# Splitting the last plain weight chunk of the second feed-forward earlier, into its own hi and lo buffers, with alternating buffers for the squares of the mix-out phase

A Trainium2 kernel in raw Bass, reviewed for correctness before it was run.

## The reference

~~~python
import math
import jax, jax.numpy as jnp
from jax import lax
import numpy as np
D_MODEL = 1024
BATCH = 1
SEQ = 512
DEPTH = 1
D_MIX = D_MODEL
D_POOL = D_MIX // 2
POOL_WINDOWS = (2, 4, 8, 16)
N_POOL_GROUPS = len(POOL_WINDOWS)
POOL_GROUP = D_POOL // N_POOL_GROUPS
D_GMLP = D_MIX - D_POOL
N_GMLP_HEADS = 8
GMLP_HEAD = D_GMLP // N_GMLP_HEADS
CHUNK = 128
D_FF = 2816
N_SUB = 3
N_MOD = 3
EPS = 1e-6
HALF_STEP = 0.5
kernel_name = "hybrid_pool_gmlp_macaron_adaln"
def rms_norm(x, g):
    xf = x.astype(jnp.float32)
    r = lax.rsqrt(jnp.mean(xf * xf, axis=-1, keepdims=True) + EPS)
    return (xf * r).astype(x.dtype) * g
def layer_norm(x, g, b):
    xf = x.astype(jnp.float32)
    mu = jnp.mean(xf, axis=-1, keepdims=True)
    var = jnp.mean(jnp.square(xf - mu), axis=-1, keepdims=True)
    return ((xf - mu) * lax.rsqrt(var + EPS)).astype(x.dtype) * g + b
def modulate(h, shift, scale):
    return h * (1.0 + scale[:, None, :]) + shift[:, None, :]
def swiglu(h, w_in, w_out):
    gu = h @ w_in
    g, u = jnp.split(gu, 2, axis=-1)
    return (jax.nn.silu(g) * u) @ w_out
def causal_multiscale_pool(xp, w_pool, pool_scale):
    B, S, _ = xp.shape
    xg = xp.reshape(B, S, N_POOL_GROUPS, POOL_GROUP)
    xf = xg.astype(jnp.float32)
    cs = jnp.cumsum(xf, axis=1)
    pos = jnp.arange(S, dtype=jnp.int32)
    outs = []
    for i, w in enumerate(POOL_WINDOWS):
        c_i = cs[:, :, i]
        c_prev = jnp.pad(c_i[:, :-w], ((0, 0), (w, 0), (0, 0)))
        cnt = jnp.minimum(pos + 1, w).astype(jnp.float32)[None, :, None]
        outs.append((c_i - c_prev) / cnt - xf[:, :, i])
    pooled = jnp.stack(outs, axis=2).astype(xp.dtype)
    mixed = jnp.einsum('bsgc,gcd->bsgd', pooled, w_pool)
    return mixed.reshape(B, S, D_POOL) * pool_scale
def chunked_spatial_gating(zb, ln_g, ln_b, w_spatial, b_spatial):
    B, S, _ = zb.shape
    z = jax.nn.gelu(zb)
    u, v = jnp.split(z, 2, axis=-1)
    v = layer_norm(v, ln_g, ln_b)
    vc = v.reshape(B, S // CHUNK, CHUNK, N_GMLP_HEADS, GMLP_HEAD)
    mask = jnp.tril(jnp.ones((CHUNK, CHUNK), dtype=bool))
    ws = jnp.where(mask[None], w_spatial, jnp.zeros((), w_spatial.dtype))
    sv = jnp.einsum('hts,bnshc->bnthc', ws, vc)
    sv = sv + jnp.transpose(b_spatial)[None, None, :, :, None]
    return u * sv.reshape(B, S, D_GMLP)
def setup_inputs(seed: int = 0) -> dict:
    key = jax.random.key(seed)
    ks = jax.random.split(key, 24)
    f32 = jnp.float32
    L, D = DEPTH, D_MODEL
    def nrm(k, shape, fan_in):
        return jax.random.normal(k, shape, f32) * (fan_in ** -0.5)
    def gain(k, shape):
        return 1.0 + 0.05 * jax.random.normal(k, shape, f32)
    return {
        "x": jax.random.normal(ks[0], (BATCH, SEQ, D), f32),
        "c": jax.random.normal(ks[1], (BATCH, D), f32),
        "w_ada": nrm(ks[2], (L, D, N_SUB * N_MOD * D), D),
        "b_ada": 0.02 * jax.random.normal(ks[3], (L, N_SUB * N_MOD * D), f32),
        "norm_ffn1_g": gain(ks[4], (L, D)),
        "ffn1_w_in": nrm(ks[5], (L, D, 2 * D_FF), D),
        "ffn1_w_out": nrm(ks[6], (L, D_FF, D), D_FF),
        "norm_mix_g": gain(ks[7], (L, D)),
        "w_mix_in": nrm(ks[8], (L, D, D_POOL + 2 * D_GMLP), D),
        "w_pool": nrm(ks[9], (L, N_POOL_GROUPS, POOL_GROUP, POOL_GROUP), POOL_GROUP),
        "pool_scale": gain(ks[10], (L, D_POOL)),
        "gmlp_ln_g": gain(ks[11], (L, D_GMLP)),
        "gmlp_ln_b": 0.02 * jax.random.normal(ks[12], (L, D_GMLP), f32),
        "w_spatial": nrm(ks[13], (L, N_GMLP_HEADS, CHUNK, CHUNK), CHUNK),
        "b_spatial": gain(ks[14], (L, N_GMLP_HEADS, CHUNK)),
        "w_mix_out": nrm(ks[15], (L, D_MIX, D), D_MIX),
        "norm_ffn2_g": gain(ks[16], (L, D)),
        "ffn2_w_in": nrm(ks[17], (L, D, 2 * D_FF), D),
        "ffn2_w_out": nrm(ks[18], (L, D_FF, D), D_FF),
        "norm_final_g": gain(ks[19], (D,)),
    }
def reference(x, c, w_ada, b_ada, norm_ffn1_g, ffn1_w_in, ffn1_w_out,
              norm_mix_g, w_mix_in, w_pool, pool_scale, gmlp_ln_g, gmlp_ln_b,
              w_spatial, b_spatial, w_mix_out, norm_ffn2_g, ffn2_w_in, ffn2_w_out,
              norm_final_g):
    B = x.shape[0]
    c_act = jax.nn.silu(c)
    for l in range(DEPTH):
        mod = (c_act @ w_ada[l] + b_ada[l]).reshape(B, N_SUB, N_MOD, D_MODEL)
        h = modulate(rms_norm(x, norm_ffn1_g[l]), mod[:, 0, 0], mod[:, 0, 1])
        x = x + HALF_STEP * mod[:, 0, 2][:, None, :] * swiglu(h, ffn1_w_in[l], ffn1_w_out[l])
        h = modulate(rms_norm(x, norm_mix_g[l]), mod[:, 1, 0], mod[:, 1, 1])
        proj = h @ w_mix_in[l]
        xa = proj[..., :D_POOL]
        zb = proj[..., D_POOL:]
        ya = causal_multiscale_pool(xa, w_pool[l], pool_scale[l])
        yb = chunked_spatial_gating(zb, gmlp_ln_g[l], gmlp_ln_b[l], w_spatial[l], b_spatial[l])
        mix = jnp.concatenate([ya, yb], axis=-1) @ w_mix_out[l]
        x = x + mod[:, 1, 2][:, None, :] * mix
        h = modulate(rms_norm(x, norm_ffn2_g[l]), mod[:, 2, 0], mod[:, 2, 1])
        x = x + HALF_STEP * mod[:, 2, 2][:, None, :] * swiglu(h, ffn2_w_in[l], ffn2_w_out[l])
    return rms_norm(x, norm_final_g)
_drawn_inputs = setup_inputs
def setup_inputs(seed=0):
    import zlib
    import numpy as np
    out = dict(_drawn_inputs(seed))
    spreads = {}
    factors = {'norm_ffn1_g': 2.728,
     'pool_scale': 2.871,
     'gmlp_ln_g': 4.97,
     'gmlp_ln_b': 27.477,
     'b_spatial': 3.495,
     'norm_ffn2_g': 3.579}
    for name, (base, spread) in spreads.items():
        noise = np.random.default_rng([zlib.crc32(name.encode()), seed]).standard_normal(out[name].shape)
        drawn = base * np.exp(spread * noise) if base else spread * noise
        out[name] = __import__('jax').numpy.asarray(drawn.astype(out[name].dtype))
    for name, factor in factors.items():
        out[name] = (out[name] * factor).astype(out[name].dtype)
    return out
~~~

## The kernel before

This version passed the check below.

Parts that the change does not touch are left out, as marked.

~~~python
from contextlib import ExitStack
import concourse.bass as bass
from concourse import mybir
P = 128
F32 = mybir.dt.float32
F32R = mybir.dt.float32r
ALU = mybir.AluOpType
ACT = mybir.ActivationFunctionType
EPS = 1e-6
HALF_STEP = 0.5
POOL_WINDOWS = (2, 4, 8, 16)
PAD = max(POOL_WINDOWS)
def build_program(nc, x, c, w_ada, b_ada, norm_ffn1_g, ffn1_w_in, ffn1_w_out, norm_mix_g, w_mix_in,
                  w_pool, pool_scale, gmlp_ln_g, gmlp_ln_b, w_spatial, b_spatial, w_mix_out,
                  norm_ffn2_g, ffn2_w_in, ffn2_w_out, norm_final_g, out):
    T, D = x.shape[1], x.shape[2]
    F = ffn1_w_out.shape[1]
    HEADS = w_spatial.shape[1]
    HC = D // 2 // HEADS
    KD, KF, KH = D // P, F // P, D // 2 // P
    NT = T // P
    NMOD = w_ada.shape[2] // P
    TILES = 2 * KD
    FULL = TILES * P
    PLAIN = (8, 2)
    UP1 = 0
    MIXIN = UP1 + PLAIN[0]
    MIXOUT = MIXIN + 2 + KD // 2
    UP2 = MIXOUT + KD // 2
    UP_AT, P_AT = (UP1, UP2), (0, PLAIN[0])
    NORM_OF = (0, 2)
    assert T == 512 and KF % 2 == 0 and D == 1024 and HEADS * HC == D // 2 and HC == 64
    FIRST = 2 * KD
    X_EVEN, X_ODD = (6, 0, 2, 4), (7, 5, 1, 3)
    FIRST_BANK = (7, 5)
    UNIT = 4 * P
    UNITS = (NMOD - FIRST) // 4
    Q = 32
    LINKS = KD + 2
    KA = KD // 2
    NQ = P // Q
    TH = T // 2
    HALVES = (slice(0, TH), slice(TH, T))
    LAST_BANK = (5, 3)
    MIX_LAST = ((2, 3), (5, 6))
    SPREAD = {1: (4, 6), 2: (4, 2)}
    def steps_of(ks, half):
        return [(k, slice(0, T) if half is None else HALVES[half], half) for k in ks]
    STEPS = {0: steps_of(range(KD), None),
             1: steps_of(range(KD // 2), 0) + steps_of(range(KD // 2), 1) + steps_of(range(KD // 2, KD), None),
             2: steps_of(range(KD), 0) + steps_of(range(KD), 1)}
    SCALED = (0, 1, 3, 4)
    HSUM_AT = ((0, HALVES[0]), (0, HALVES[1]), (KD // 2, HALVES[1]), (KD // 2, HALVES[0]))
    HSUMS = (1, 1 + KD // 2, 1 + KD, 1 + KD + KD // 2)
    HALVED = (0, 1, 2, MIXIN + 1, UP2 + 1)
    GF = KF // 2
    BL = KD // 2 * P
    SW = 7 * BL
    DN = GF * P
    D1_AT = SW - DN
    NS = tuple(KF - p for p in PLAIN)
    N0 = tuple(GF - p for p in PLAIN)
    PIECES = ((0, 2), (2, 5), (5, 7))
    EARLY, EARLY_K = (2, 4), 2 * BL // P
# ... lines 65 to 68 left out
    UP_ITEMS = tuple({up_item(f, n) for n in range(NS[f])} for f in range(2))
# ... lines 70 to 75 left out
    ADA_PLAIN = {0: (0,), 1: (1, 2), 2: (3,), 3: (4,), 4: (5, 6), 5: (7,)}
    ADA_IN = ((0, 2, 4, 6, 20, 21, 22, 23), (1, 3, 5, 7))
    HOSTED = ({down_item(0, g, m): 8 + 7 * g + n for g, ms in enumerate(((0, 1, 2, 3, 4, 5, 7), (0, 1, 2, 3, 4)))
               for n, m in enumerate(ms)},
              {down_item(1, 0, m): 24 + m for m in range(4)})
    TAKES = ((0, 2), (2, 8), (8, 12), (12, 13), (13, 14))
    assert sorted(ADA_IN[0] + ADA_IN[1] + tuple(HOSTED[0].values()) + tuple(HOSTED[1].values())) == list(range(2 * UNITS))
    def used(part, steps=KD // 2):
        return part // 2 * LINKS + part % 2 * (KD // 2) + steps
    def hosted_before(f, i):
        return sum(1 for j in HOSTED[f] if j <= i and j % 2 == i % 2)
    LONG_LAG = {1: KD * KD, 2: KD + 2}
    H_AT = {0: 0, 1: KD, 2: KD + len(STEPS[1])}
    X_AT = {0: 0, 1: KD - 1, 2: 2 * KD - 3}
    SQ_AT = {0: 0, 1: KD, 2: 2 * KD - 1}
    LAST_AT = {0: 0, 1: 2, 2: 6}
    DONE_AT = {1: 0, 2: 2, 3: 5}
    LAST_SQ = {1: (1, 2), 2: (4, 6), 3: (7, 8)}
    rows, at = {}, 0
    for name, n in (("b_ada", NMOD), ("g1", KD), ("gmix", KD), ("g2", KD), ("gfin", KD),
                    ("pool_scale", KH), ("c", KD)):
        rows[name] = at
        at += n
    NV = at
    ctx = ExitStack()
    with ctx:
        def sb(name, shape, dt=F32, scope=ctx):
            return scope.enter_context(nc.sbuf_tensor(name, shape, dt))
        def sem(name):
            return ctx.enter_context(nc.semaphore(name))
        xT = sb("xT", [P, KD, T])
        with ExitStack() as over_w:
            sw_raw = sb("sw_raw", [P, 2, SW], F32, over_w)
            sw_hi = sb("sw_hi", [P, SW], F32R, over_w)
            sw_lo_b = sb("sw_lo_b", [P, SW - D1_AT], F32R, over_w)
            ev = sb("ev", [P, 9, TH], F32, over_w)
        ada_raw = sb("ada_raw", [P, 2, KA // 2, UNIT])
        beside_w = sb("beside_w", [P, UNIT])
        w_raw2 = sb("w_raw", [P, 2, FULL])
        w_split = sb("w_split", [P, 2, 2, FULL], F32R)
        w_raw = [w_raw2[:, 0], w_raw2[:, 1]]
        w_hi = [w_split[:, 0, 0], w_split[:, 1, 0]]
        w_lo = [w_split[:, 0, 1], w_split[:, 1, 1]]
        ada_part = sb("ada_part", [P, UNITS, UNIT // Q])
        fold = sb("fold", [P, P])
        work = sb("work", [P, 5, T])
# ... lines 122 to 161 left out
        with ExitStack() as over_a:
            before_more = sb("before_more", [P, 8 * KA * TH + 2 * GF * T], F32, over_a)
            more_raw = sb("more_raw", [P, 2, KA // 2, UNIT], F32, over_a)
        with ExitStack() as over_a:
            before_xs = sb("before_xs", [P, 8 * KA * TH + GF * T + (GF - KD) * T], F32, over_a)
            xs = sb("xs", [P, KD, T], F32, over_a)
        with ExitStack() as over_a:
            before_first = sb("before_first", [P, 8 * KA * TH + KA * T], F32, over_a)
            sw_first = sb("sw_first", [P, SW], F32, over_a)
        sums_hi = sb("sums_hi", [P, 4, KA, TH], F32R)
        sums_lo = sb("sums_lo", [P, 4, KA, TH], F32R)
        b_hi = sb("b_hi", [P, GF, T], F32R)
        b_lo = sb("b_lo", [P, GF, T], F32R)
        aside = sb("aside", [P, 16])
        sw_lo_a = sb("sw_lo_a", [P, 5 * BL], F32R)
        ps = ctx.enter_context(nc.psum_tensor("ps", [P, 8, T], F32))
        SUM, MOD = 6, 7
        MOD_ODD = 5
        mv = small[:, 0:2 * NT].rearrange("p (t s) -> p t s", s=2)
        rstd_in = small[:, 8:8 + NT]
        rstd = small[:, 12:12 + NT]
        minus_half = small[:, 16:16 + NT]
        inv_count = small[:, 20:20 + PAD]
        r_tok = small[:, 36:36 + NT]
        dummy = small[:, 40:41]
# ... lines 187 to 205 left out
        mix_full = sem("mix_full")
        out_full = sem("out_full")
        consts = sem("consts")
        dve_const = sem("dve_const")
        ws_masked = sem("ws_masked")
        vec_T = sem("vec_T")
        vcol_ready = sem("vcol_ready")
        cact_ready = sem("cact_ready")
        lo_half = sem("lo_half")
        first_rows = sem("first_rows")
        first_turned = sem("first_turned")
        first_taken = sem("first_taken")
        first_gain = sem("first_gain")
        mod_ready = sem("mod_ready")
        mod_link = sem("mod_link")
        x_T = sem("x_T")
        x_sq = sem("x_sq")
        x_even = sem("x_even")
        x_odd = sem("x_odd")
# ... lines 225 to 338 left out
        def _(sp):
# ... lines 340 to 368 left out
            def load_ada(part):
                b = int(part in ADA_IN[1])
                n = ADA_IN[b].index(part)
                for s in range(2):
                    if n:
                        sp.wait_ge(ada_link, used(ADA_IN[b][n - 1], (s + 1) * KA // 2))
                    k0 = part % 2 * KA + s * KA // 2
                    sp.dma_start((ada_raw, more_raw)[b][:, s], w_ada_v[:, k0:k0 + KA // 2, ada_cols(part)])\
# ... lines 377 to 398 left out
                load_first(k)
            w_two = [w[0].rearrange("(h k p) (s n) -> p h k s n", p=P, h=2, s=2) for w in (ffn1_w_in, ffn2_w_in)]
            w_down = [w[0].rearrange("(k p) n -> p k n", p=P) for w in (ffn1_w_out, ffn2_w_out)]
            def host_free(f, i):
                if i - 2 in HOSTED[f]:
                    sp.wait_ge(ada_link, used(HOSTED[f][i - 2]))
            def sw_free(f, i, whole=True):
                if f and i == 0:
                    sp.wait_ge(y_ready, KD)
                elif i < 2:
                    sp.wait_ge(lo_ready, UP_AT[f] + PLAIN[f] - 1 + i)
                    if i:
                        sp.wait_ge(chunk_done, UP_AT[f] + PLAIN[f] - 1)
                else:
                    sp.wait_ge(sw_lo_ready[f], pieces(f, i - 1))
                    if whole:
                        host_free(f, i)
            def load_up(f, n):
                i, tile = up_item(f, n), PLAIN[f] + n
# ... lines 418 to 421 left out
                for j, h, side in ((4, 0, 1), (0, 0, 0), (1, 0, 1), (6, 1, 1), (3, 1, 0)):
                    sp.dma_start(to[:, j], w_two[f][:, h, :, side, cols]).then_inc(sw_full[f][s], 16)
            def load_down2(f, g, m):
                i = down_item(f, g, m)
# ... lines 426 to 436 left out
            for j in range(2, PLAIN[0]):
# ... lines 438 to 440 left out
                for part in {2: (0,), 3: (1,), 4: (2,), 5: (3, 4), 6: (5,), 7: (6, 7)}.get(j, ()):
                    load_ada(part)
            sp.wait_ge(ada_link, used(6))
            for n in range(N0[0]):
                load_up(0, n)
# ... lines 446 to 539 left out
        def _(act):
            def split_hi(number):
                raw, hi, lo = ring(number)
                act.wait_ge(raw_full[number % 2], number // 2 * 32 + 32)
                if number >= 2:
                    act.wait_ge(chunk_done, number - 1)
                nc.scalar.copy(hi, raw).then_inc(hi_ready, 1)
            def h_his(n, i0, i1):
                for i in range(i0, i1):
                    k, cols, half = STEPS[n][i]
# ... lines 550 to 553 left out
            def root(n, half):
                act.wait_ge(sum_done, 2 * (n - 1) + half + 1)
                c = slice(half * NT // 2, (half + 1) * NT // 2)
                nc.scalar.activation(r_tok[:, c], ps[:, MOD, c], ACT.Sqrt, bias=eps_col,
                                     scale=1.0 / D).then_inc(root_ready, 1)
            def split_hi_part(number, part):
                raw, hi, lo = ring(number)
                if part == 0:
                    act.wait_ge(raw_full[number % 2], number // 2 * 32 + 32)
                    if number == 2:
                        act.wait_ge(first_rows, 2)
                    else:
                        act.wait_ge(chunk_done, number - 1)
                c = slice(part * FULL // 2, (part + 1) * FULL // 2)
                ins = nc.scalar.copy(hi[:, c], raw[:, c])
                ins.then_inc(hi_half if part == 0 else hi_ready, 1)
            def split_hi_lead(g, half):
                act.wait_ge(raw_full[half] if half or g else lead_full, 32 if half or g else 16)
                for j in range(2):
                    ins = nc.scalar.copy(pair_view(w_hi, j)[:, g, half * KA:(half + 1) * KA, :],
                                         two_view(half)[:, g, j])
                ins.then_inc(hi_ready if half else hi_half, 1)
            def load_vec(name, v):
                n = v.shape[-1] // P
                nc.scalar.dma_start(vrow[rows[name]:rows[name] + n, :],
                                    v.rearrange("a (k p) -> (a k) p", p=P)).then_inc(vec_full, 16)
# ... lines 580 to 598 left out
            for i, k in enumerate(X_ODD):
                act.wait_ge(x_T, k + 1)
                nc.scalar.copy(xT[:, k, :], ps[:, k, :]).then_inc(x_odd, 1)
            split_hi_lead(0, 0)
            h_his(0, 0, 1)
            split_hi_lead(1, 0)
            nc.scalar.activation(dummy, ones[:, 0:1], ACT.Silu)
            h_his(0, 1, KA)
            for g in range(2):
                split_hi_lead(g, 1)
            h_his(0, KA, KD)
            for part in range(2):
                split_hi_part(2, part)
            def square(m, n):
                act.wait_ge(x_new, X_AT[n] + m + 1)
                act.wait_ge(sq_added, SQ_AT[n] + m + 1)
                nc.scalar.activation(work[:, 0, :], xT[:, m, :], ACT.Square).then_inc(sq_ready, 1)
            def square_half(m, half, n, dst):
                cols = HALVES[half]
                act.wait_ge(last_new, n)
                nc.scalar.activation(work[:, dst, cols], xT[:, m, cols], ACT.Square).then_inc(last_sq, 1)
            def copy_out_half(half):
                act.wait_ge(out_T, KD + half)
                t0 = half * NT // 2
                src = ps[:, (SUM, 4)[half], 0:TH].rearrange("p (t f) -> p t f", f=P)
                nc.scalar.copy(out_tok[:, t0:t0 + NT // 2, (KD - 1) * P:D], src).then_inc(out_copied, 1)
            def finish(half):
                t = half * NT // 2 + 1
# ... lines 627 to 630 left out
            def copy_out(m):
                act.wait_ge(out_T, m + 1)
                src = ps[:, SUM, :].rearrange("p (t f) -> p t f", t=NT)
                nc.scalar.copy(out_tok[:, :, bass.ds(m * P, P)], src).then_inc(out_copied, 1)
            def plain_silu(f, j):
                act.wait_ge(chunk_done, UP_AT[f] + j + 1)
                if P_AT[f] + j:
                    act.wait_ge(prod_ready, P_AT[f] + j)
                nc.scalar.activation(work[:, 0, :], ps[:, 2 * (j % 2), :], ACT.Silu).then_inc(silu_ready, 1)
            def plain_hi(f, j):
                act.wait_ge(prod_ready, P_AT[f] + j + 1)
                nc.scalar.copy(b_hi[:, j, :], work[:, 1, :]).then_inc(a_hi_ready, 1)
            def hsum_split(f, r):
                act.wait_ge(hsum_ready[f], HSUMS[r])
# ... lines 645 to 647 left out
            def cast_up(f, n, c):
                i = up_item(f, n)
                if i == 0:
                    act.wait_ge(chunk_done, UP_AT[f] + PLAIN[f] - 1)
                elif i - 1 in UP_ITEMS[f]:
                    act.wait_ge(sw_used[f], pieces(f, i - 1) + c + 1)
# ... lines 654 to 786 left out
            for t in range(NT):
                act.wait_ge(chunk_done, MIXIN + 2)
                nc.scalar.activation(v_tok[:, t, :], ps[:, t, :], ACT.Gelu_apprx_tanh).then_inc(v_gelu, 1)
            for q in range(2):
# ... lines 791 to 793 left out
            for q in range(2):
                act.wait_ge(chunk_done, MIXIN + 3 + q)
                for g in range(2):
                    nc.scalar.copy(xa[:, 2 * q + g, PAD:PAD + T], ps[:, (4, 5, 0, 1)[2 * q + g], :])\
                        .then_inc(xa_ready, 1)
                split_hi(MIXIN + 4 + q)
            for q in range(2):
                act.wait_ge(chunk_done, MIXIN + 5 + q)
                for g in range(2):
                    nc.scalar.activation(u_gelu[:, 2 * q + g, :], ps[:, (2, 3, 4, 5)[2 * q + g], :],
# ... lines 804 to 809 left out
                                     scale=vec("pool_scale", g)).then_inc(y_hi_ready, 1)
            split_hi(MIXOUT + 1)
            for g in range(KH):
                act.wait_ge(y32_ready, g + 1)
                nc.scalar.copy(y_hi[:, KH + g, :], pooled[:, g, :]).then_inc(y_hi_ready, 1)
            nc.scalar.activation(dummy, ones[:, 0:1], ACT.Sqrt)
            for q in range(KD // 2 - 1):
                if q < 2:
                    split_hi(MIXOUT + 2 + q)
                for m in (2 * q, 2 * q + 1):
                    square(m, 1)
            split_hi(UP2)
            act.wait_ge(sq_added, SQ_AT[2])
            square_half(KD - 2, 0, LAST_AT[1] + 1, 2)
            square_half(KD - 1, 0, LAST_AT[1] + 2, 0)
            root(2, 0)
            square_half(KD - 2, 1, LAST_AT[1] + 3, 2)
            h_his(2, 0, 3)
            square_half(KD - 1, 1, LAST_AT[1] + 4, 0)
            h_his(2, 3, 6)
            root(2, 1)
            split_hi_part(UP2 + 1, 0)
            h_his(2, 6, 8)
            split_hi_part(UP2 + 1, 1)
            h_his(2, 8, len(STEPS[2]))
            plain_silu(1, 0)
            hsum_split(1, 0)
            for c in range(3):
                cast_up(1, 0, c)
            hsum_split(1, 1)
            hsum_split(1, 2)
            plain_hi(1, 0)
            plain_silu(1, 1)
            first_group(1)
            for n in range(N0[1], NS[1]):
                up_slot(1, n)
            for m in range(KD - 1):
# ... lines 847 to 851 left out
                copy_out(m)
            act.wait_ge(sq_added, SQ_AT[2] + KD)
            for half in range(2):
                square_half(KD - 1, half, LAST_AT[2] + half + 1, 0)
# ... lines 856 to 859 left out
        def _(dve):
            def split_lo(number):
                raw, hi, lo = ring(number)
                dve.wait_ge(hi_ready, number + 1)
                nc.vector.tensor_tensor(lo, raw, hi.bitcast(F32), ALU.subtract).then_inc(lo_ready, 1)
            def split_lo_part(number, part):
                raw, hi, lo = ring(number)
                if part:
                    dve.wait_ge(hi_ready, number + 1)
                else:
                    dve.wait_ge(hi_half, HALVED.index(number) + 1)
                c = slice(part * FULL // 2, (part + 1) * FULL // 2)
                ins = nc.vector.tensor_tensor(lo[:, c], raw[:, c], hi[:, c].bitcast(F32), ALU.subtract)
                ins.then_inc(lo_ready if part else lo_half, 1)
            def split_lo_lead(g, half):
                dve.wait_ge(hi_ready if half else hi_half, g + 1)
                for j in range(2):
                    hi, lo = (pair_view(w, j)[:, g, half * KA:(half + 1) * KA, :] for w in (w_hi, w_lo))
                    ins = nc.vector.tensor_tensor(lo, two_view(half)[:, g, j], hi.bitcast(F32), ALU.subtract)
                ins.then_inc(lo_ready if half else lo_half, 1)
            def invert(n, r):
                dve.wait_ge(root_ready, n)
                nc.vector.reciprocal(r, r).then_inc(r_ready, 1)
                dve.wait_ge(r_ready, n)
# ... lines 884 to 905 left out
            def lo_step(n, i):
                k, cols, half = STEPS[n][i]
                dve.wait_ge(h_hi_ready, H_AT[n] + i + 1)
                nc.vector.scalar_tensor_tensor(
                    h_lo[:, k, cols], xs[:, k, cols] if n != 1 else work[:, SCALED[i % 4], cols],
                    mod_col(3 * n, k),
                    h_hi[:, k, cols].bitcast(F32), ALU.add, ALU.subtract).then_inc(h_ready, 1)
            def norm(n, i0, i1):
                def last_lo(i):
                    return len(STEPS[n]) - 1 if i == len(STEPS[n]) - 1 else i - (1 if i < LONG_LAG[n] else 2)
                for i in range(i0, i1):
# ... lines 917 to 939 left out
            def ada_steps(part, raw_of, full_of):
                u, k0 = part // 2, part % 2 * KA
                acc, turned = work[:, 3, :], work[:, 4, :]
                for q in range(KA):
                    k = k0 + q
                    if u or k:
                        dve.wait_ge(ada_link, u * LINKS + k)
                    full, count = full_of(q)
                    dve.wait_ge(full, count)
                    if k == 0:
                        ins = nc.vector.tensor_scalar(acc, raw_of(q), c_act[:, 0:1], None, ALU.mult)
                    else:
                        ins = nc.vector.scalar_tensor_tensor(acc, raw_of(q), c_act[:, k:k + 1], acc, ALU.mult,
                                                             ALU.add)
                    ins.then_inc(ada_link, 1)
                if part % 2:
                    dve.wait_ge(ada_link, u * LINKS + KD)
                    nc.vector.transpose(turned, acc).then_inc(ada_link, 1)
                    dve.wait_ge(ada_link, u * LINKS + (KD + 1))
                    nc.vector.reduce_sum(ada_part[:, u, :], turned.rearrange("p (b q) -> p b q", q=Q),
                                         axis=mybir.AxisListType.X).then_inc(ada_link, 1)
            def ada_own(part):
                b = int(part in ADA_IN[1])
# ... lines 963 to 966 left out
                ada_steps(HOSTED[f][i], lambda q: host_view(i % 2)[:, q, :], lambda q: (full, count))
            def update(m, n_mm, bank, gate):
                dve.wait_ge(chunk_done, n_mm)
                nc.vector.scalar_tensor_tensor(xT[:, m, :], ps[:, bank, :], gate, xT[:, m, :],
                                               ALU.mult, ALU.add).then_inc(x_new, 1)
            def update_half(m, half, bank, gate):
                cols = HALVES[half]
                nc.vector.scalar_tensor_tensor(xT[:, m, cols], ps[:, bank, cols], gate, xT[:, m, cols],
                                               ALU.mult, ALU.add).then_inc(last_new, 1)
            def add_squares(sq_n):
                dve.wait_ge(sq_ready, sq_n)
                nc.vector.tensor_tensor(work[:, 1, :], work[:, 1, :], work[:, 0, :], ALU.add)\
                    .then_inc(sq_added, 1)
            def final_gain(m):
                dve.wait_ge(x_new, X_AT[2] + m + 1)
                if m:
                    dve.wait_ge(out_T, m)
                nc.vector.tensor_scalar(work[:, 2, :], xT[:, m, :], vec("gfin", m), None, ALU.mult)\
                    .then_inc(yg_scaled, 1)
            def finish(half):
                cols, n = HALVES[half], LAST_AT[2] + half + 1
# ... lines 988 to 999 left out
            def hsum_1(f):
                nc.vector.tensor_tensor(xs[:, 0:KA, lo_half_cols], xs[:, 0:KA, lo_half_cols],
                                        xs[:, 0:KA, hi_half_cols], ALU.subtract).then_inc(hsum_ready[f], 1)
            def hsum_3(f):
                dve.wait_ge(hsum_ready[f], 1)
                for k in range(KA):
                    nc.vector.scalar_tensor_tensor(xs[:, k, hi_half_cols], xs[:, KA + k, hi_half_cols],
                                                   shift_diff[:, k:k + 1], xs[:, k, hi_half_cols],
                                                   ALU.add, ALU.subtract).then_inc(hsum_ready[f], 1)
            def hsum_2(f):
                dve.wait_ge(hsum_ready[f], 1 + KA)
                for k in range(KA):
                    nc.vector.scalar_tensor_tensor(xs[:, KA + k, hi_half_cols], xs[:, KA + k, hi_half_cols],
                                                   mod_col(3 * NORM_OF[f], KA + k), xs[:, k, lo_half_cols],
                                                   ALU.add, ALU.add).then_inc(hsum_ready[f], 1)
            def hsum_4(f):
                dve.wait_ge(hsum_ready[f], 1 + 2 * KA)
# ... lines 1017 to 1237 left out
            for m in range(KD - 1):
                if m == 0:
                    product_of(0, NS[0] - 1)
                    product_rest(0, NS[0] - 1)
                    dve.wait_ge(b_ready[0], NS[0])
                    nc.vector.memset(work[:, 1, :], 0.0).then_inc(sq_added, 1)
                rest_down(0, 1, m + 1)
                if m == KD - 2:
                    take_mod(1)
                    gains(1, "gmix", 4)
                    dve.wait_ge(mod_ready, 2)
                if down_item(0, 1, m) in HOSTED[0]:
                    ada_hosted(0, down_item(0, 1, m))
                if m == KD - 3:
                    split_lo(MIXIN)
                update_last(0, m)
                add_squares(X_AT[0] + m + 1)
            dve.wait_ge(last_done, 1)
            update_half(KD - 1, 0, LAST_BANK[0], half_gate[:, 0, KD - 1:KD])
            diagonal(2, 0, NT // 2)
            dve.wait_ge(r_spread, 2)
            norm(1, 0, 2)
            dve.wait_ge(last_done, 2)
            update_half(KD - 1, 1, LAST_BANK[1], half_gate[:, 0, KD - 1:KD])
            norm(1, 2, 4)
            diagonal(3, NT // 2, NT)
# ... lines 1264 to 1269 left out
            split_lo(MIXIN + 2)
            dve.wait_ge(h_ready, H_AT[1] + len(STEPS[1]))
            ada_own(20)
            split_lo(MIXIN + 3)
# ... lines 1274 to 1280 left out
            for t in range(NT):
                nc.vector.tensor_scalar(v_tok[:, t, :], v_tok[:, t, :], mv[:, t, 0:1], rstd[:, t:t + 1],
                                        ALU.subtract, ALU.mult).then_inc(ln_link, 1)
            dve.wait_ge(mix_full, 16 * (3 + HEADS))
            for t in range(NT):
                dve.wait_ge(ln_link, NT + t + 1)
                nc.vector.tensor_tensor(v_tok[:, t, :], v_tok[:, t, :], ln_g[:], ALU.mult).then_inc(ln_link, 1)
            for t in range(NT):
                dve.wait_ge(ln_link, 2 * NT + t + 1)
                nc.vector.tensor_tensor(v_tok[:, t, :], v_tok[:, t, :], ln_b[:], ALU.add).then_inc(vn_ready, 1)
            split_lo(MIXIN + 4)
            for g, w in enumerate(POOL_WINDOWS):
# ... lines 1293 to 1302 left out
                nc.vector.tensor_tensor(pooled[:, g, 0:w], pooled[:, g, 0:w], xa[:, g, PAD:PAD + w],
                                        ALU.subtract).then_inc(pooled_ready, 1)
            split_lo(MIXOUT)
            ada_own(21)
# ... lines 1307 to 1312 left out
            for g in range(KH):
# ... lines 1314 to 1317 left out
                b3 = bias_t[:, g:g + 1, :].to_broadcast([P, NT, P])
                nc.vector.tensor_tensor(v3, sv3, b3, ALU.add).then_inc(gate_link, 1)
                dve.wait_ge(gate_link, g + 1)
                nc.vector.tensor_tensor(pooled[:, g, :], pooled[:, g, :], u_gelu[:, g, :], ALU.mult)\
# ... lines 1322 to 1328 left out
            nc.vector.tensor_tensor(y_lo[:, KD - 1, :], pooled[:, KH - 1, :],
                                    y_hi[:, KD - 1, :].bitcast(F32), ALU.subtract).then_inc(y_ready, 1)
            nc.vector.memset(work[:, 1, :], 0.0).then_inc(sq_added, 1)
            ada_own(22)
            for q in range(KD // 2 - 1):
                if q < 2:
                    split_lo(MIXOUT + 2 + q)
                if q == 2:
                    take_mod(2)
                    gains(2, "g2", 7)
                    dve.wait_ge(mod_ready, 3)
                    shift_difference(1)
                    add_blocks(1, 0, 0, 2)
                for m in (2 * q, 2 * q + 1):
                    update(m, MIXOUT + q + 1, 2 * (q % 2) + m % 2, mod_col(5, m))
                    add_squares(X_AT[1] + m + 1)
                if q == 0:
                    ada_own(23)
            for g in range(2):
                dve.wait_ge(last_done, DONE_AT[2] + 1 + g)
                update_half(KD - 2 + g, 0, MIX_LAST[0][g], mod_col(5, KD - 2 + g))
            split_lo(UP2)
            add_blocks(1, 0, 2)
            diagonal(4, 0, NT // 2)
            dve.wait_ge(last_done, DONE_AT[2] + 3)
            update_half(KD - 2, 1, MIX_LAST[1][0], mod_col(5, KD - 2))
            dve.wait_ge(r_spread, 4)
            norm(2, 0, 3)
            dve.wait_ge(chunk_done, UP2)
            update_half(KD - 1, 1, MIX_LAST[1][1], mod_col(5, KD - 1))
            norm(2, 3, 6)
            diagonal(5, NT // 2, NT)
            norm(2, 6, 8)
            dve.wait_ge(r_spread, 5)
            norm(2, 8, len(STEPS[2]))
            dve.wait_ge(h_ready, H_AT[2] + len(STEPS[2]))
            split_lo_part(UP2 + 1, 0)
            hsum_1(1)
            split_lo_part(UP2 + 1, 1)
            plain_product(1, 0)
            hsum_rest(1, 0)
            rest_up(1, 0, 0)
            hsum_3(1)
            hsum_2(1)
            rest_up(1, 0, 1)
            hsum_rest(1, 2)
            hsum_rest(1, 1)
            hsum_4(1)
# ... lines 1377 to 1406 left out
            for m in range(KD - 1):
                if m == 0:
                    product_of(1, NS[1] - 1)
                    product_rest(1, NS[1] - 1)
                    dve.wait_ge(b_ready[1], NS[1])
                    nc.vector.memset(work[:, 1, :], 0.0).then_inc(sq_added, 1)
                rest_down(1, 1, m + 1)
                update_last(1, m)
                final_gain(m)
                add_squares(X_AT[2] + m + 1)
            for half in range(2):
                finish(half)
        @block.tensor
        def _(pe):
            def product(dst, w_h, w_l, a_h, a_l, start, stop):
                nc.tensor.matmul(dst, w_h, a_h, start=start, stop=False)
                nc.tensor.matmul(dst, w_h, a_l, start=False, stop=False)
                return nc.tensor.matmul(dst, w_l, a_h, start=False, stop=stop)
            def pair(s, number, banks, src_hi, src_lo, wait_k=None):
                pe.wait_ge(lo_ready, number + 1)
                hi, lo = pair_view(w_hi, s), pair_view(w_lo, s)
                for k in range(KD):
                    if wait_k:
                        wait_k(k)
                    for g in range(2):
                        ins = product(ps[:, banks[g], :], hi[:, g, k, :], lo[:, g, k, :],
                                      src_hi[:, k, :], src_lo[:, k, :], k == 0, k == KD - 1)
                ins.then_inc(chunk_done, 1)
            def sum_units(n):
                u0, u1 = TAKES[n]
                pe.wait_ge(ada_link, u1 * LINKS)
                pe.wait_ge(dve_const, 2 + PAD + P // Q)
                if n:
# ... lines 1440 to 1512 left out
            def first_products(j, s):
# ... lines 1514 to 1518 left out
                if j == KD - 1:
                    ins.then_inc(chunk_done, 1)
            pe.wait_ge(cact_ready, 1)
            first_rows_of(0)
# ... lines 1523 to 1545 left out
            def plain(f, j):
                number = UP_AT[f] + j
                hi, lo = (w.rearrange("p (s k n) -> p s k n", s=2, n=P) for w in ring(number)[1:])
                for g in range(2):
                    if g == 0:
                        pe.wait_ge(lo_half, HALVED.index(number) + 1)
                    else:
                        pe.wait_ge(lo_ready, number + 1)
                    for k in range(KD):
                        ins = product(ps[:, 2 * (j % 2) + g, :], hi[:, g, k, :], lo[:, g, k, :], h_hi[:, k, :],
                                      h_lo[:, k, :], k == 0, k == KD - 1)
                ins.then_inc(chunk_done, 1)
            def half_product(j, dst, src_hi, src_lo, start, stop):
                w_h, w_l = sw_block(sw_hi, j), lo_block(j)
                for k in range(KA):
                    nc.tensor.matmul(dst, w_h[:, k, :], src_hi[:, k, :], start=start and k == 0, stop=False,
                                     skip_group_check=True)
                    nc.tensor.matmul(dst, w_h[:, k, :], src_lo[:, k, :], start=False, stop=False,
                                     skip_group_check=True)
                    ins = nc.tensor.matmul(dst, w_l[:, k, :], src_hi[:, k, :], start=False,
                                           stop=stop and k == KA - 1, skip_group_check=True)
# ... lines 1567 to 1730 left out
            for q in range(KD // 2):
# ... lines 1732 to 1735 left out
                else:
                    pe.wait_ge(x_new, X_AT[1] + 2 * (q - 1))
                if q < KD // 2 - 1:
                    pair(q % 2, MIXOUT + q, (2 * (q % 2), 2 * (q % 2) + 1), y_hi, y_lo,
                         (y_block, None, units_at)[q])
            pe.wait_ge(lo_ready, UP2)
            for half in range(2):
                for g in range(2):
# ... lines 1744 to 1751 left out
                    if not (half and g):
                        ins.then_inc(last_done, 1)
            ins.then_inc(chunk_done, 1)
            pe.wait_ge(x_new, X_AT[2])
            pe.wait_ge(lo_ready, UP2 + 1)
            for half in range(2):
                for k in range(KD):
                    pe.wait_ge(h_ready, H_AT[2] + half * KD + k + 1)
                    for g in range(2):
                        ins = pair_half(0, UP2, k, g, g, half, h_hi, h_lo)
                    if half == 0 and k == 1:
                        sum_last(2, 1, (2, 0))
                    if half == 0 and k == 4:
                        spread(5, SPREAD[2][1], HALVES[1])
            ins.then_inc(chunk_done, 1)
            pe.wait_ge(prod_ready, P_AT[1])
            plain(1, 1)
            def units_beside(k, n):
                if k == GF // 2 + 1:
                    pe.wait_ge(root_ready, 5)
                    sum_units(n)
            for n in range(N0[1]):
                strassen(1, n)
            for m in range(KD):
                down2(1, 0, m, (lambda k, m=m: units_beside(k, 3 + m // 2)) if m in (1, 3) else None)
            for n in range(N0[1], NS[1]):
# ... lines 1778 to 1782 left out
            for m in range(KD - 1):
                down2(1, 1, m, lambda k, m=m: transpose_out(m - 1) if m and k == GF // 2 else None)
            pe.wait_ge(x_new, X_AT[2] + KD - 2)
            pe.wait_ge(sw_lo_ready[1], pieces(1, down_item(1, 1, KD - 1)) + 1)
            down2_half(KD - 1, 0)
# ... lines 1788 to 1792 left out
_INS = ["x", "c", "w_ada", "b_ada", "norm_ffn1_g", "ffn1_w_in", "ffn1_w_out", "norm_mix_g", "w_mix_in",
        "w_pool", "pool_scale", "gmlp_ln_g", "gmlp_ln_b", "w_spatial", "b_spatial", "w_mix_out",
        "norm_ffn2_g", "ffn2_w_in", "ffn2_w_out", "norm_final_g"]
def kernel(**inputs):
# ... lines 1797 to 1802 left out
    for name in _INS:
        a = _np.ascontiguousarray(inputs[name])
        arrays[f"in_{name}_dram"] = a
        args.append(nc.dram_tensor(f"in_{name}_dram", a.shape, _mybir.dt.from_np(a.dtype),
                                   kind="ExternalInput").ap())
    x = inputs["x"]
    args.append(nc.dram_tensor("out_dram", x.shape, _mybir.dt.from_np(_np.dtype(x.dtype)),
# ... lines 1810 to 1814 left out
~~~

## The change

The last ring chunk, `UP2 + 1`, is taken out of the `w_hi`/`w_lo` ring so that its hi/lo split can run during mix-out. `last_hi` lies over the finished `ada_raw`. The lo part is divided among `last_lo_a`, `last_lo_b` and `last_lo_c`, and a new `plain_last` reads them on the tensor engine. In the same phase, squares alternate between `work[:, 0]` and `work[:, 2]`, so ScalarE and VectorE wait for each other less often.

~~~diff
--- before.py
+++ after.py
@@ -51,9 +51,9 @@
              2: steps_of(range(KD), 0) + steps_of(range(KD), 1)}
     SCALED = (0, 1, 3, 4)
     HSUM_AT = ((0, HALVES[0]), (0, HALVES[1]), (KD // 2, HALVES[1]), (KD // 2, HALVES[0]))
     HSUMS = (1, 1 + KD // 2, 1 + KD, 1 + KD + KD // 2)
-    HALVED = (0, 1, 2, MIXIN + 1, UP2 + 1)
+    HALVED = (0, 1, 2, MIXIN + 1)
     GF = KF // 2
     BL = KD // 2 * P
     SW = 7 * BL
     DN = GF * P
@@ -89,8 +89,10 @@
     X_AT = {0: 0, 1: KD - 1, 2: 2 * KD - 3}
     SQ_AT = {0: 0, 1: KD, 2: 2 * KD - 1}
     LAST_AT = {0: 0, 1: 2, 2: 6}
     DONE_AT = {1: 0, 2: 2, 3: 5}
+    def square_at(n, m):
+        return m % 2 * 2 if n == 1 else 0
     LAST_SQ = {1: (1, 2), 2: (4, 6), 3: (7, 8)}
     rows, at = {}, 0
     for name, n in (("b_ada", NMOD), ("g1", KD), ("gmix", KD), ("g2", KD), ("gfin", KD),
                     ("pool_scale", KH), ("c", KD)):
@@ -108,8 +110,11 @@
             sw_raw = sb("sw_raw", [P, 2, SW], F32, over_w)
             sw_hi = sb("sw_hi", [P, SW], F32R, over_w)
             sw_lo_b = sb("sw_lo_b", [P, SW - D1_AT], F32R, over_w)
             ev = sb("ev", [P, 9, TH], F32, over_w)
+        with ExitStack() as over_w:
+            last_hi = sb("last_hi", [P, FULL], F32R, over_w)
+            last_lo_b = sb("last_lo_b", [P, KA * P], F32R, over_w)
         ada_raw = sb("ada_raw", [P, 2, KA // 2, UNIT])
         beside_w = sb("beside_w", [P, UNIT])
         w_raw2 = sb("w_raw", [P, 2, FULL])
         w_split = sb("w_split", [P, 2, 2, FULL], F32R)
@@ -167,14 +172,18 @@
             xs = sb("xs", [P, KD, T], F32, over_a)
         with ExitStack() as over_a:
             before_first = sb("before_first", [P, 8 * KA * TH + KA * T], F32, over_a)
             sw_first = sb("sw_first", [P, SW], F32, over_a)
+        with ExitStack() as over_a:
+            before_last = sb("before_last", [P, 8 * KA * TH + GF * T + 16], F32, over_a)
+            last_lo_a = sb("last_lo_a", [P, KD * P], F32R, over_a)
         sums_hi = sb("sums_hi", [P, 4, KA, TH], F32R)
         sums_lo = sb("sums_lo", [P, 4, KA, TH], F32R)
         b_hi = sb("b_hi", [P, GF, T], F32R)
         b_lo = sb("b_lo", [P, GF, T], F32R)
         aside = sb("aside", [P, 16])
         sw_lo_a = sb("sw_lo_a", [P, 5 * BL], F32R)
+        last_lo_c = sb("last_lo_c", [P, KA * P], F32R)
         ps = ctx.enter_context(nc.psum_tensor("ps", [P, 8, T], F32))
         SUM, MOD = 6, 7
         MOD_ODD = 5
         mv = small[:, 0:2 * NT].rearrange("p (t s) -> p t s", s=2)
@@ -211,8 +220,10 @@
         vec_T = sem("vec_T")
         vcol_ready = sem("vcol_ready")
         cact_ready = sem("cact_ready")
         lo_half = sem("lo_half")
+        last_hi_ready = sem("last_hi_ready")
+        last_lo_ready = sem("last_lo_ready")
         first_rows = sem("first_rows")
         first_turned = sem("first_turned")
         first_taken = sem("first_taken")
         first_gain = sem("first_gain")
@@ -404,8 +415,12 @@
                     sp.wait_ge(ada_link, used(HOSTED[f][i - 2]))
             def sw_free(f, i, whole=True):
                 if f and i == 0:
                     sp.wait_ge(y_ready, KD)
+                elif f and i == 1:
+                    sp.wait_ge(lo_ready, UP2 + 1)
+                    sp.wait_ge(last_lo_ready, 3)
+                    sp.wait_ge(chunk_done, UP2 + 1)
                 elif i < 2:
                     sp.wait_ge(lo_ready, UP_AT[f] + PLAIN[f] - 1 + i)
                     if i:
                         sp.wait_ge(chunk_done, UP_AT[f] + PLAIN[f] - 1)
@@ -566,8 +581,12 @@
                         act.wait_ge(chunk_done, number - 1)
                 c = slice(part * FULL // 2, (part + 1) * FULL // 2)
                 ins = nc.scalar.copy(hi[:, c], raw[:, c])
                 ins.then_inc(hi_half if part == 0 else hi_ready, 1)
+            def split_hi_last():
+                act.wait_ge(raw_full[1], (UP2 + 1) // 2 * 32 + 32)
+                act.wait_ge(ada_link, used(23))
+                nc.scalar.copy(last_hi[:], w_raw[1]).then_inc(last_hi_ready, 1)
             def split_hi_lead(g, half):
                 act.wait_ge(raw_full[half] if half or g else lead_full, 32 if half or g else 16)
                 for j in range(2):
                     ins = nc.scalar.copy(pair_view(w_hi, j)[:, g, half * KA:(half + 1) * KA, :],
@@ -610,10 +629,10 @@
             for part in range(2):
                 split_hi_part(2, part)
             def square(m, n):
                 act.wait_ge(x_new, X_AT[n] + m + 1)
-                act.wait_ge(sq_added, SQ_AT[n] + m + 1)
-                nc.scalar.activation(work[:, 0, :], xT[:, m, :], ACT.Square).then_inc(sq_ready, 1)
+                act.wait_ge(sq_added, SQ_AT[n] + (max(m, 1) if n == 1 else m + 1))
+                nc.scalar.activation(work[:, square_at(n, m), :], xT[:, m, :], ACT.Square).then_inc(sq_ready, 1)
             def square_half(m, half, n, dst):
                 cols = HALVES[half]
                 act.wait_ge(last_new, n)
                 nc.scalar.activation(work[:, dst, cols], xT[:, m, cols], ACT.Square).then_inc(last_sq, 1)
@@ -815,8 +834,10 @@
             nc.scalar.activation(dummy, ones[:, 0:1], ACT.Sqrt)
             for q in range(KD // 2 - 1):
                 if q < 2:
                     split_hi(MIXOUT + 2 + q)
+                else:
+                    split_hi_last()
                 for m in (2 * q, 2 * q + 1):
                     square(m, 1)
             split_hi(UP2)
             act.wait_ge(sq_added, SQ_AT[2])
@@ -827,12 +848,9 @@
             h_his(2, 0, 3)
             square_half(KD - 1, 1, LAST_AT[1] + 4, 0)
             h_his(2, 3, 6)
             root(2, 1)
-            split_hi_part(UP2 + 1, 0)
-            h_his(2, 6, 8)
-            split_hi_part(UP2 + 1, 1)
-            h_his(2, 8, len(STEPS[2]))
+            h_his(2, 6, len(STEPS[2]))
             plain_silu(1, 0)
             hsum_split(1, 0)
             for c in range(3):
                 cast_up(1, 0, c)
@@ -870,8 +888,14 @@
                     dve.wait_ge(hi_half, HALVED.index(number) + 1)
                 c = slice(part * FULL // 2, (part + 1) * FULL // 2)
                 ins = nc.vector.tensor_tensor(lo[:, c], raw[:, c], hi[:, c].bitcast(F32), ALU.subtract)
                 ins.then_inc(lo_ready if part else lo_half, 1)
+            def split_lo_last():
+                dve.wait_ge(last_hi_ready, 1)
+                for to, c in ((last_lo_a, slice(0, KD * P)), (last_lo_b, slice(KD * P, (KD + KA) * P)),
+                              (last_lo_c, slice((KD + KA) * P, FULL))):
+                    nc.vector.tensor_tensor(to[:], w_raw[1][:, c], last_hi[:, c].bitcast(F32), ALU.subtract)\
+                        .then_inc(last_lo_ready, 1)
             def split_lo_lead(g, half):
                 dve.wait_ge(hi_ready if half else hi_half, g + 1)
                 for j in range(2):
                     hi, lo = (pair_view(w, j)[:, g, half * KA:(half + 1) * KA, :] for w in (w_hi, w_lo))
@@ -972,11 +996,11 @@
             def update_half(m, half, bank, gate):
                 cols = HALVES[half]
                 nc.vector.scalar_tensor_tensor(xT[:, m, cols], ps[:, bank, cols], gate, xT[:, m, cols],
                                                ALU.mult, ALU.add).then_inc(last_new, 1)
-            def add_squares(sq_n):
-                dve.wait_ge(sq_ready, sq_n)
-                nc.vector.tensor_tensor(work[:, 1, :], work[:, 1, :], work[:, 0, :], ALU.add)\
+            def add_squares(n, m):
+                dve.wait_ge(sq_ready, X_AT[n] + m + 1)
+                nc.vector.tensor_tensor(work[:, 1, :], work[:, 1, :], work[:, square_at(n, m), :], ALU.add)\
                     .then_inc(sq_added, 1)
             def final_gain(m):
                 dve.wait_ge(x_new, X_AT[2] + m + 1)
                 if m:
@@ -1250,9 +1274,9 @@
                     ada_hosted(0, down_item(0, 1, m))
                 if m == KD - 3:
                     split_lo(MIXIN)
                 update_last(0, m)
-                add_squares(X_AT[0] + m + 1)
+                add_squares(0, m)
             dve.wait_ge(last_done, 1)
             update_half(KD - 1, 0, LAST_BANK[0], half_gate[:, 0, KD - 1:KD])
             diagonal(2, 0, NT // 2)
             dve.wait_ge(r_spread, 2)
@@ -1338,16 +1362,23 @@
                     gains(2, "g2", 7)
                     dve.wait_ge(mod_ready, 3)
                     shift_difference(1)
                     add_blocks(1, 0, 0, 2)
+                    for m in (2, 3):
+                        add_squares(1, m)
                 for m in (2 * q, 2 * q + 1):
                     update(m, MIXOUT + q + 1, 2 * (q % 2) + m % 2, mod_col(5, m))
-                    add_squares(X_AT[1] + m + 1)
                 if q == 0:
                     ada_own(23)
+                    for m in (0, 1):
+                        add_squares(1, m)
+            for m in (4, 5):
+                add_squares(1, m)
             for g in range(2):
                 dve.wait_ge(last_done, DONE_AT[2] + 1 + g)
                 update_half(KD - 2 + g, 0, MIX_LAST[0][g], mod_col(5, KD - 2 + g))
+                if g == 0:
+                    split_lo_last()
             split_lo(UP2)
             add_blocks(1, 0, 2)
             diagonal(4, 0, NT // 2)
             dve.wait_ge(last_done, DONE_AT[2] + 3)
@@ -1361,11 +1392,9 @@
             norm(2, 6, 8)
             dve.wait_ge(r_spread, 5)
             norm(2, 8, len(STEPS[2]))
             dve.wait_ge(h_ready, H_AT[2] + len(STEPS[2]))
-            split_lo_part(UP2 + 1, 0)
             hsum_1(1)
-            split_lo_part(UP2 + 1, 1)
             plain_product(1, 0)
             hsum_rest(1, 0)
             rest_up(1, 0, 0)
             hsum_3(1)
@@ -1412,9 +1441,9 @@
                     nc.vector.memset(work[:, 1, :], 0.0).then_inc(sq_added, 1)
                 rest_down(1, 1, m + 1)
                 update_last(1, m)
                 final_gain(m)
-                add_squares(X_AT[2] + m + 1)
+                add_squares(2, m)
             for half in range(2):
                 finish(half)
         @block.tensor
         def _(pe):
@@ -1553,8 +1582,20 @@
                         pe.wait_ge(lo_ready, number + 1)
                     for k in range(KD):
                         ins = product(ps[:, 2 * (j % 2) + g, :], hi[:, g, k, :], lo[:, g, k, :], h_hi[:, k, :],
                                       h_lo[:, k, :], k == 0, k == KD - 1)
+                ins.then_inc(chunk_done, 1)
+            def last_lo(g, k):
+                if g == 0:
+                    return last_lo_a[:, k * P:(k + 1) * P]
+                return last_lo_b[:, k * P:(k + 1) * P] if k < KA else last_lo_c[:, (k - KA) * P:(k - KA + 1) * P]
+            def plain_last():
+                hi = last_hi.rearrange("p (s k n) -> p s k n", s=2, n=P)
+                for g in range(2):
+                    pe.wait_ge(last_lo_ready, 3 if g else 1)
+                    for k in range(KD):
+                        ins = product(ps[:, 2 + g, :], hi[:, g, k, :], last_lo(g, k), h_hi[:, k, :], h_lo[:, k, :],
+                                      k == 0, k == KD - 1)
                 ins.then_inc(chunk_done, 1)
             def half_product(j, dst, src_hi, src_lo, start, stop):
                 w_h, w_l = sw_block(sw_hi, j), lo_block(j)
                 for k in range(KA):
@@ -1764,9 +1805,9 @@
                     if half == 0 and k == 4:
                         spread(5, SPREAD[2][1], HALVES[1])
             ins.then_inc(chunk_done, 1)
             pe.wait_ge(prod_ready, P_AT[1])
-            plain(1, 1)
+            plain_last()
             def units_beside(k, n):
                 if k == GF // 2 + 1:
                     pe.wait_ge(root_ready, 5)
                     sum_units(n)
~~~

## The check

The check is the build for the chip, then a run in the instruction-level simulator with its race detector on. The run must end, and the outputs must be finite and agree with the reference within bounds. The ways it can end:

A. it passes
B. a data race: two accesses to the same memory (SBUF, PSUM or DRAM) that nothing orders, a PSUM bank conflict among them
C. a semaphore race: a wait that different increments can meet, or an increment or clear that is not ordered with a wait and can change what the wait sees
D. deadlock or hang: instructions wait on each other for ever, whether the build finds the cycle, the simulator stops, or the run times out
E. NaN or inf turns up in an output or on the way
F. wrong values: finite, but they differ from the reference by more than the check allows
G. a read of memory that was never written or still holds another tile's data, or an access out of bounds
H. the build refuses the kernel: no space, an operand or instruction that the hardware rules do not allow, or a check of the builder such as low-precision accumulation
I. the chip stops the program with an error

## The review, before the run

**Geometry, in fp32 words per partition.**
- After `xT`, `ada_raw` takes 0..2048, `beside_w` 2048..2560, `w_raw` 2560..6656 and `w_split` 6656..14848.
- `last_hi` covers `ada_raw` exactly, and `last_lo_b` covers `beside_w` exactly.
- `sw_raw` slot 0 is 0..3584 and slot 1 is 3584..7168.
- In the second region `b_lo` starts at 13824, and `last_lo_a` is 13840..14864. It lies in `b_lo` rows 0 to 2, past `sw_first` (ends 13824) and before `xs` (starts 15360).

**`last_hi` over `ada_raw`.** ScalarE waits for `ada_link` >= `used(23)` = 118. Part 23 is the last in `ADA_IN[0]`, so no DMA or read of `ada_raw` follows. Safe.

**Strassen item 1, slot 1.** It overwrites most of `w_raw` and the first 512 words of `w_hi[0]`. Its waits are `lo_ready` 19, `last_lo_ready` 3 and `chunk_done` 19. These cover the VectorE readers, the ScalarE reads behind them, and the PE. The old `lo_ready` 20 would never arrive now, and this branch no longer asks for it.

**Strassen item 2, slot 0.** It overwrites `last_hi` and `last_lo_b`, yet waits only for `sw_lo_ready[f] >= pieces(f, 1)`. The third lo piece of item 0 goes to `sw_lo_b`, which lies over `w_hi[1]`. The old `plain(1, 1)` read `w_hi[1]`, so the passing version must already order that piece after `chunk_done` 20. `plain_last` keeps that count, so the order carries over. Item 0 appears to use `sw_first`, judging by its `y_ready` wait.

**Counts.** `HALVED` loses only its last entry, so other indices stand. `hi_ready` and `lo_ready` now end at 19. The visible waits need no more: `split_lo(UP2)` wants 19 and PE wants 19. `last_hi_ready` ends at 1 and `last_lo_ready` at 3, each with a single producer. `plain_last` waits for 1, then 3, matching a, then b and c.

**Squares.** Before this phase `sq_added` is 8, and the memset makes it 9. Squares 0 and 1 wait for 9. Squares 2, 3, 4 and 5 wait for 10, 11, 12 and 13, which is the add that read the same slot. Six adds end at 15 = `SQ_AT[2]`, which ScalarE awaits before `square_half` reuses slots 2 and 0. `sq_ready` thresholds 8 to 13 match.

**Deadlock.** ScalarE at q = 2 needs chunk 19, which needs raw slot 1 free after `split_lo(17)`. VectorE does that at q = 1, once `split_hi(17)` is done. ScalarE reaches that after squares 0 and 1, which need no add. `ada_own(23)` precedes the q = 2 wait. No visible cycle.

**Indices and PSUM.** `last_lo(g, k)` matches the "(s k n)" layout. Banks 2 and 3 equal the old `2 * (j % 2) + g`. PE has waited for all `h_ready` counts first, so the spread in bank 2 has been consumed. The arithmetic is unchanged.

**Least trusted: `last_lo_a` inside `b_lo`.** `plain_hi(1, 0)` writes `b_hi[:, 0, :]`, and VectorE later writes `b_lo[:, 0, :]`, covering words 0..495 of `last_lo_a`. ScalarE runs `plain_hi(1, 0)` before `plain_silu(1, 1)`, the first visible ScalarE wait for `chunk_done` 20. The VectorE write is among the omitted lines after `hsum_4(1)`. If it waits only for `a_hi_ready`, nothing orders it after the g = 0 matmuls, and that is a race. If it follows the `sw_lo_b` piece or another wait for chunk 20, it is ordered. The deliberate 16-word offset suggests this area was mapped with care, but does not prove it.

**Smaller doubts.** `last_lo_c` adds 2 KiB per partition to a layout already near 205 KiB, against roughly 208 KiB usable according to the Trainium skill's SBUF page. The location of `y_hi`/`y_lo` is also hidden. They stay live while `split_lo_last` runs.

Chances: A 50%, B 34%, C 1%, D 3%, E 1%, F 4%, G 2%, H 5%, I 0%.

Forecast: A

## The result

The version failed with a data race.

~~~text
RaceCondition: Single-core race (core 0)
READ(work) without proper synchronization with prior op WRITE(work) which is DVE instruction #536, but this READ is only synchronized with DVE instructions through #534.
Prior Instruction I-3236 : DVE TensorTensor wait:S[sq_ready]>=8 out=[dt.float32@work_set+512:[[2560, 128], [1, 512]]] in=[dt.float32@work_set+512:[[2560, 128], [1, 512]], dt.float32@work_set:[[2560, 128], [1, 512]]] op=AluOpType.add  update:S[sq_added]++1
Current Instruction I-3238 : DVE TensorTensor wait:S[sq_ready]>=9 out=[dt.float32@work_set+512:[[2560, 128], [1, 512]]] in=[dt.float32@work_set+512:[[2560, 128], [1, 512]], dt.float32@work_set+1024:[[2560, 128], [1, 512]]] op=AluOpType.add  update:S[sq_added]++1
~~~

## The repair

A later version passed the same check. Against the failing version:

~~~diff
--- before.py
+++ after.py
@@ -993,18 +993,20 @@
                 dve.wait_ge(chunk_done, n_mm)
                 nc.vector.scalar_tensor_tensor(xT[:, m, :], ps[:, bank, :], gate, xT[:, m, :],
                                                ALU.mult, ALU.add).then_inc(x_new, 1)
             def update_half(m, half, bank, gate):
                 cols = HALVES[half]
                 nc.vector.scalar_tensor_tensor(xT[:, m, cols], ps[:, bank, cols], gate, xT[:, m, cols],
                                                ALU.mult, ALU.add).then_inc(last_new, 1)
             def add_squares(n, m):
                 dve.wait_ge(sq_ready, X_AT[n] + m + 1)
+                if n == 1:
+                    dve.wait_ge(sq_added, SQ_AT[1] + 1 + m)
                 nc.vector.tensor_tensor(work[:, 1, :], work[:, 1, :], work[:, square_at(n, m), :], ALU.add)\
                     .then_inc(sq_added, 1)
             def final_gain(m):
                 dve.wait_ge(x_new, X_AT[2] + m + 1)
                 if m:
                     dve.wait_ge(out_T, m)
                 nc.vector.tensor_scalar(work[:, 2, :], xT[:, m, :], vec("gfin", m), None, ALU.mult)\
                     .then_inc(yg_scaled, 1)
             def finish(half):
~~~

## Why

**The fault.** `work[:, 1, :]` holds the running sum of squares, and every `add_squares` both reads and writes it on VectorE. The change removed the order between two consecutive adds and put no other in its place.

**How it was ordered before.** VectorE waits only for `sq_ready`, which ScalarE raises. Old square m waited for `SQ_AT[n] + m + 1`, a count reached only after the memset and adds 0 to m−1. So add m−1 raised `sq_added`, square m followed it, and add m followed `sq_ready`. The single-slot handshake on `work[:, 0]` also ordered the accumulator.

**What the change did.** For n = 1 the wait becomes `SQ_AT[n] + (max(m, 1) if n == 1 else m + 1)`. `SQ_AT[1]` is 8, the memset makes 9, and add j makes 10 + j.
- Square 1 waits for 9, the memset alone.
- Square m for m ≥ 2 waits for 8 + m, which is add m−2.

That protects each slot of squares but no longer places add m after add m−1.

**The message.** `X_AT[1]` is 7, so `sq_ready` >= 8 is add 0 and >= 9 is add 1. At 512 words per row, offset 512 is `work[:, 1]`, offset 0 is `work[:, 0]` and 1024 is `work[:, 2]`. Add 1 reads the sum that add 0 wrote, and nothing it has waited for includes add 0.

The number 534 fits the code. Just before these adds, `ada_own(23)` ends in a transpose, a wait on the transpose, and a `reduce_sum` that VectorE does not wait for. The transpose and the `reduce_sum` would be #534 and #535, with add 0 as #536. This mapping is an inference, because part of `ada_own` is left out.

**Which pairs are exposed.** Moving the adds into pairs matters too. Square 2 needs `x_new` 10, from update 2, which follows add 1 in VectorE order. Square 4 needs `x_new` 12, from update 4, which follows add 3. If the detector counts earlier instructions of an engine as done with a later one, as "through #534" suggests, pairs 1–2 and 3–4 stay ordered. Squares 1, 3 and 5 depend on updates that precede adds 0, 2 and 4, so pairs 0–1, 2–3 and 4–5 are unordered. The tool stopped at the first; the others were not reported.

**The repair.** Two lines do all the work: `if n == 1:` and `dve.wait_ge(sq_added, SQ_AT[1] + 1 + m)`. Add m now waits for 9 + m, exactly add m−1's increment, or the memset's for m = 0. The producer always precedes the waiter on VectorE, so no cycle arises. This is a real dependency, so it cures the fault rather than hiding it. Phases 0 and 2 keep the full ScalarE handshake and do not need it.

The printed repair changes nothing else, and that version passed. So the new weight buffers, their overlays and `plain_last` hold under this check. Whether the failing version would have given wrong values is not settled; the run stopped at the race.

## On a chip

It could do harm: the Trainium skill's VectorE page reports that on trn2 the drain between two VectorE operations does not make a same-engine read-after-write safe, with the end of a just-written tile read stale when no semaphore stands between. Here both adds stream the same 512 columns in the same order, so each column may well be read only after its write has landed, but that is an inference, and that page does not measure this pattern. Whether a chip would return a wrong sum is not settled by anything shown.

## The review in hindsight

The review missed the fault. It had the decisive numbers: "Squares 0 and 1 wait for 9. Squares 2, 3, 4 and 5 wait for 10, 11, 12 and 13, which is the add that read the same slot." It used them to show that a slot of squares is not overwritten too early, and in its deadlock argument.

It never asked what orders the adds among themselves on `work[:, 1, :]`. The step "`sq_ready` thresholds 8 to 13 match" checked counts but not what those counts now imply. The line `nc.vector.tensor_tensor(work[:, 1, :], work[:, 1, :], work[:, square_at(n, m), :], ALU.add)` names the accumulator as both output and input. Its only wait is `sq_ready`. Square 1 released at 9 means add 1 may start without add 0's increment at 10.

The same file gives the hint: `ada_steps` waits on `ada_link` before each step that rereads `acc`, on VectorE itself.

It put 34% on a race, and its least trusted point was `last_lo_a` inside `b_lo`. The passing repair leaves that overlay untouched, so the suspicion did not hold under this check.

## What to carry to other kernels

When a handshake between two engines is loosened to double-buffer what passes between them, list every buffer that the old handshake ordered, not only the one that was doubled. An accumulator that one engine reads and writes in place may have been ordered solely by the round trip through the other engine. Off TensorE, program order on one engine is no substitute: compute which increment each operation has waited for, and check that it includes the previous write of the accumulator. If it does not, the engine needs a wait that does, for instance on its own completion count, or an explicit drain.
